# A change to a kernel

A Trainium2 kernel in raw Bass. Each change is traced through the code before it is run; then its result is given, and at the end why.

## The inputs

From the reference program:

~~~python
D_MODEL = 2048
BATCH = 1
SEQ = 256
DEPTH = 1
DEC_BATCH = 8
DEC_SEQ = 4
PAST_LEN = 2048
PAGE_SIZE = 128
N_HEADS = 16
HEAD_DIM = 64
ATTN_WIDTH = N_HEADS * HEAD_DIM
POOL_WIDTH = D_MODEL - ATTN_WIDTH
IN_WIDTH = 3 * ATTN_WIDTH + POOL_WIDTH
POOL_WINDOWS = (2, 4, 8, 16)
N_POOL_GROUPS = len(POOL_WINDOWS)
POOL_GROUP_WIDTH = POOL_WIDTH // N_POOL_GROUPS
POOL_BUF = max(POOL_WINDOWS) - 1
DILATED = ((128, 1), (512, 4), (2048, 16))
MAX_WINDOW = max(w for w, _ in DILATED)
QBLOCK = 128
NUM_BUCKETS = 32
MAX_DISTANCE = MAX_WINDOW
N_GROUPS = 4
EXPERTS_PER_GROUP = 4
N_EXPERTS = N_GROUPS * EXPERTS_PER_GROUP
TOP_K_INNER = 2
D_EXPERT = 512
EPS = 1e-6
SCALE = HEAD_DIM ** -0.5
NEG_INF = -1e30
kernel_name = 'hymba_pool_dilated_hmoe_step'
_drawn_inputs = setup_inputs
def setup_inputs(seed: int = 0) -> dict:
    key = jax.random.key(seed)
    ks = jax.random.split(key, 24)
    win_buf = min(MAX_WINDOW, PAST_LEN)
    nrm = jax.random.normal
    def w(k, shape, fan_in):
        return nrm(k, shape, jnp.float32) * fan_in ** -0.5
    return {
        'x_prompt': nrm(ks[0], (BATCH, SEQ, D_MODEL), jnp.float32),
        'x_sample': nrm(ks[1], (DEC_BATCH, DEC_SEQ, D_MODEL), jnp.float32),
        'cache_k': nrm(ks[2], (DEPTH, DEC_BATCH, win_buf, N_HEADS, HEAD_DIM), jnp.float32),
        'cache_v': nrm(ks[3], (DEPTH, DEC_BATCH, win_buf, N_HEADS, HEAD_DIM), jnp.float32),
        'state_pool': nrm(ks[4], (DEPTH, DEC_BATCH, POOL_BUF, POOL_WIDTH), jnp.float32),
        'rel_bias': 0.5 * nrm(ks[5], (NUM_BUCKETS, N_HEADS), jnp.float32),
        'ln1_w': 1.0 + 0.1 * nrm(ks[6], (DEPTH, D_MODEL), jnp.float32),
        'w_in': w(ks[7], (DEPTH, D_MODEL, IN_WIDTH), D_MODEL),
        'q_norm_w': 1.0 + 0.1 * nrm(ks[8], (DEPTH, HEAD_DIM), jnp.float32),
        'k_norm_w': 1.0 + 0.1 * nrm(ks[9], (DEPTH, HEAD_DIM), jnp.float32),
        'w_pool': w(ks[10], (DEPTH, N_POOL_GROUPS, POOL_GROUP_WIDTH, POOL_GROUP_WIDTH), POOL_GROUP_WIDTH),
        'pool_scale': 1.0 + 0.1 * nrm(ks[11], (DEPTH, POOL_WIDTH), jnp.float32),
        'w_o': w(ks[12], (DEPTH, D_MODEL, D_MODEL), D_MODEL),
        'ln2_w': 1.0 + 0.1 * nrm(ks[13], (DEPTH, D_MODEL), jnp.float32),
        'w_router_group': w(ks[14], (DEPTH, D_MODEL, N_GROUPS), D_MODEL),
        'b_router_group': 0.01 * nrm(ks[15], (DEPTH, N_GROUPS), jnp.float32),
        'w_router_expert': w(ks[16], (DEPTH, D_MODEL, N_EXPERTS), D_MODEL),
        'b_router_expert': 0.01 * nrm(ks[17], (DEPTH, N_EXPERTS), jnp.float32),
        'w_gate': w(ks[18], (DEPTH, N_EXPERTS, D_MODEL, D_EXPERT), D_MODEL),
        'w_up': w(ks[19], (DEPTH, N_EXPERTS, D_MODEL, D_EXPERT), D_MODEL),
        'w_down': w(ks[20], (DEPTH, N_EXPERTS, D_EXPERT, D_MODEL), D_EXPERT),
    }
def setup_inputs(seed=0):
    import zlib
    import numpy as np
    out = dict(_drawn_inputs(seed))
    spreads = {}
    factors = {'q_norm_w': 2.925, 'b_router_group': 64.0, 'b_router_expert': 9.675}
    for name, (base, spread) in spreads.items():
        noise = np.random.default_rng([zlib.crc32(name.encode()), seed]).standard_normal(out[name].shape)
        drawn = base * np.exp(spread * noise) if base else spread * noise
        out[name] = __import__('jax').numpy.asarray(drawn.astype(out[name].dtype))
    for name, factor in factors.items():
        out[name] = (out[name] * factor).astype(out[name].dtype)
    return out
~~~

## The kernel

This version passes the check below. Parts that the changes do not touch are left out, as marked.

~~~python
from contextlib import ExitStack
import math
import numpy as np
import concourse.bass as bass
from concourse import mybir
from concourse.alu_op_type import AluOpType as ALU
F32 = mybir.dt.float32
I32 = mybir.dt.int32
BF16 = mybir.dt.bfloat16
ACT = mybir.ActivationFunctionType
AX = mybir.AxisListType
P = 128
D = 2048
DC = D // P
SEQ, DEC_B, DEC_T, PAST = 256, 8, 4, 2048
NS = DEC_B * DEC_T
# ... lines 17 to 21 left out
PW = D - AW
IN_W = 3 * AW + PW
TILE = 512
POOL_W = (2, 4, 8, 16)
BUF = 15
# ... lines 27 to 34 left out
SLOTS = 6
SLOT = 4096
# ... lines 37 to 57 left out
def shape_constants():
# ... lines 59 to 81 left out
    for g, w in enumerate(POOL_W):
# ... lines 83 to 85 left out
        for b in range(DEC_B):
            for t in range(DEC_T):
                at = BUF + t
                for r in range(at - w + 1, at + 1):
                    if r < BUF:
                        pool[b * BUF + r, 1536 + g * 32 + b * 4 + t] = 1.0 / w
                    else:
                        pool[b * 4 + r - BUF, 1664 + g * 32 + b * 4 + t] = 1.0 / w
                pool[b * 4 + t, 1664 + g * 32 + b * 4 + t] -= 1.0
    out["c_pool"] = pool
    eye = np.eye(P, dtype=np.float32)
# ... lines 97 to 99 left out
    out["c_eye"] = np.concatenate([eye, eye[::-1], own], axis=1).copy()
# ... lines 101 to 113 left out
        self.eng, self.sem, self.n = eng, sem, 0
# ... lines 115 to 130 left out
def build(nc, a, o, ctx):
    def sb(name, shape, dt=F32):
        return ctx.enter_context(nc.sbuf_tensor(name, shape, dt))
    def sem(name):
        return ctx.enter_context(nc.semaphore(name))
    ring = sb("ring", [P, SLOTS, SLOT])
    HT = sb("HT", [P, DC * TOK])
    X = sb("X", [P, 3 * D])
    Z = sb("Z", [P, 3 * IN_W])
    eye2 = sb("eye2", [P, 2 * P + 8])
    small = sb("small", [P, 16 + 16 + 128 + 8 + 16 * 20 + 20 + 16])
# ... lines 142 to 147 left out
    PS = ctx.enter_context(nc.psum_tensor("PS", [P, 8, TILE], F32))
# ... lines 149 to 151 left out
    x_rows = X[:, :].rearrange("p (c d) -> p c d", d=D)
    z = Z[:, :].rearrange("p (c n) -> p c n", n=IN_W)
    eye, flip = eye2[:, 0:P], eye2[:, P:2 * P]
    own4, own32 = eye2[:, 2 * P:2 * P + 4], eye2[:, 2 * P + 4:2 * P + 8]
    ln1T, ln2T = small[:, 0:16], small[:, 16:32]
    qkw = small[:, 32:160].rearrange("p (w d) -> p w d", d=HD)
    pscale = small[:, 160:168]
    wr = small[:, 168:488].rearrange("p (c n) -> p c n", n=20)
    rb = small[:, 488:508]
    relP = small[0:33, 508:524]
# ... lines 162 to 164 left out
    k_tile = [v.rearrange("p (s n) -> p s n", n=AW) for v in (ring[:, 4, 0:3 * AW], ring[:, 5, 0:3 * AW], X[:, 3072:6144])]
    q_tile = [ring[:, 4 + n, 3 * AW:4 * AW] for n in range(2)]
# ... lines 167 to 174 left out
    state = X[0:DEC_B * BUF, 4096:5120]
# ... lines 176 to 180 left out
    part, fold = zT[:, 0:TILE], aux[:, 3776:3776 + NS]
    dT = [zT[:, :].rearrange("p (b t) -> p b t", b=2), ring[:, 3, 3 * AW:3 * AW + 2 * TOK].rearrange("p (c t) -> p c t", t=TOK)]
    v_tile = [ring[:, 2 * n:2 * n + 2, :].rearrange("p a n -> p (a n)")[:, 0:7 * AW].rearrange(
        "p (s n) -> p s n", n=AW) for n in range(2)]
    T = ring[:, 4, :].rearrange("p (h n) -> p h n", h=H)
    c_one = ring[0:33, 5, 0:384]
    c_pool = ring[:, 5, 0:1792]
    wpool = ring[:, 5, 1792:3840].rearrange("p (g c e) -> p g c e", g=4, c=2)
    x1T = X[:, 0:DC * TOK].rearrange("p (c t) -> p c t", t=TOK)
    route = X[:, 4608:4608 + 653]
    R = X[:, 5264:5264 + 460]
    LG = X[0:20, 5728:5728 + TOK]
    R2 = X[:, 6016:6144]
    Pm = Z[:, 2048:3200].rearrange("p (c k n) -> p c k n", c=3, k=3)
    GT = gates[:, 0:(NQ + 2) * GV].rearrange("p (n v) -> p n v", v=GV)
    GS = [gates[:, (NQ + 2 + n) * GV:(NQ + 3 + n) * GV] for n in range(2)]
    XG = [X[:, n * D:(n + 1) * D] for n in range(2)]
    HTG = [v.rearrange("p (c t) -> p c t", t=4 * CAP) for v in (HT[:, 0:4096], Z[:, 4096:8192])]
    OUT = [Z[:, 8192 + 2048 * n:10240 + 2048 * n] for n in range(2)]
    SGT = [Z[:, 256 * n:256 * n + 256].rearrange("p (h t) -> p h t", t=P) for n in range(2)]
    SIL, HID = Z[:, 512:1024], Z[:, 1024:1536]
    HIDT = Z[:, 1536:2048].rearrange("p (f t) -> p f t", t=P)
    SR, SG = Z[:, 3200:3456], Z[:, 3456:3712]
    selb = [ranks[:, 2 * P + 12 + 16 * c:2 * P + 28 + 16 * c] for c in range(PASSES)]
    slot_no = route[:, 2 * P + 1:2 * P + 1 + CAP]
    g_scr = nc.dram_tensor("g_scr", (H, 384), F32).ap()
    q_scr = nc.dram_tensor("q_scr", (NS, AW), F32).ap()
    near_scr = nc.dram_tensor("near_scr", (P, 512), F32).ap()
    xT_scr = nc.dram_tensor("xT_scr", (P, DC * TOK), F32).ap()
# ... lines 210 to 215 stand in the diff
    x1_stored, x1_last = sem("x1_stored"), sem("x1_last")
    xT_kept, xT_stored, xT_in = sem("xT_kept"), sem("xT_stored"), [sem(f"xT_in{g}") for g in range(4)]
    stored, pstored = sem("stored"), sem("pstored")
    dve_step, act_step = sem("dve_step"), sem("act_step")
    squares, root_in, roots = sem("squares"), sem("root_in"), sem("roots")
    h_turned, h_moved = sem("h_turned"), sem("h_moved")
    rms_ready = sem("rms_ready")
    bias_mm, g_ready = sem("bias_mm"), sem("g_ready")
    proj_done, z_moved, part_moved, fold_ready, fold_done = (
        sem(n) for n in ("proj_done", "z_moved", "part_moved", "fold_ready", "fold_done"))
    normed = sem("normed")
    k_in, q_in = [sem(f"k_in{n}") for n in range(3)], [sem(f"q_in{n}") for n in range(2)]
    q_stored, near_in, k_used, q_zero = sem("q_stored"), sem("near_in"), sem("k_used"), sem("q_zero")
    sTq, sTk, sTq_moved, sTk_moved = (sem(n) for n in ("sTq", "sTk", "sTq_moved", "sTk_moved"))
    near_zero, near_out, near_back = sem("near_zero"), [sem(f"near_out{n}") for n in range(2)], sem("near_back")
    kt_turned, ktn, near_done, near_moved, new_done, new_moved = (
        sem(n) for n in ("kt_turned", "ktn", "near_done", "near_moved", "new_done", "new_moved"))
    scored, sm_in, sm_exp, sm_norm, sm_turned, ptn_moved, ptm_moved = (
        sem(n) for n in ("scored", "sm_in", "sm_exp", "sm_norm", "sm_turned", "ptn_moved", "ptm_moved"))
    v_in = [sem(f"v_in{n}") for n in range(2)]
    vn_in, o_zero, o_done, os_moved, sOT, ot_moved = (
        sem(n) for n in ("vn_in", "o_zero", "o_done", "os_moved", "sOT", "ot_moved"))
    d_done, d_moved, y_done, y_moved = (sem(n) for n in ("d_done", "d_moved", "y_done", "y_moved"))
    pT, qk_moved, pS, s_added, p_negmax, p_exp, p_inv, p_norm = (
        sem(n) for n in ("pT", "qk_moved", "pS", "s_added", "p_negmax", "p_exp", "p_inv", "p_norm"))
# ... lines 241 to 245 left out
        sem(n) for n in ("exp_in", "oh_ready", "rank_done", "pm_ready", "idx_done", "idx_ready", "gates_ready"))
# ... lines 247 to 250 left out
    piece_in = [sem(f"piece_in{n}") for n in range(3)]
# ... lines 252 to 254 left out
        sem(n) for n in ("sr_ready", "sgt_done", "sgt_moved", "sel_ready", "erank_done", "combined", "out_moved"))
# ... lines 256 to 258 left out
    w_in_t = a["w_in"][0].rearrange("(c p) n -> p c n", p=P)
    w_o_t = a["w_o"][0].rearrange("(c p) n -> p c n", p=P)
    xp_t = a["x_prompt"][0].rearrange("(c p) d -> p c d", p=P)
    xs_t = a["x_sample"].rearrange("b t d -> (b t) d")
    def load_half(q, w_t, col, par, half):
        s = 2 * par + half
        q.dma_start(ring[:, s, :].rearrange("p (c n) -> p c n", n=TILE),
                    w_t[:, half * 8:half * 8 + 8, col:col + TILE]).then_inc(landed[s], 16)
    def load_columns(q, w_t, col, par):
        for half in range(2):
            load_half(q, w_t, col, par, half)
    def mid_rows(q, name, b, dst, done):
        q.dma_start(dst, a[name][0, b, PAST - 512:PAST - NEAR].rearrange("(s p) h d -> p s (h d)", p=P)).then_inc(done, 16)
    def far_rows(q, name, b, dst, done):
        src = a[name][0, b, 0:PAST - 512].rearrange("(s x j) h d -> x s j (h d)", j=16, x=32)
        for t in range(DEC_T):
            q.dma_start(dst[t:P:4, :, :], src[:, :, t, :]).then_inc(done, 16)
    def near_rows(q, name, b, dst, done):
        q.dma_start(dst, a[name][0, b, PAST - NEAR:PAST].rearrange("p h d -> p (h d)")).then_inc(done, 16)
# ... lines 278 to 284 stand in the diff
    BASE_WO = [4] * 4
    BASE_MOE = [n + 2 for n in BASE_WO] + [0] * 5
    slots = [ring[:, n, :] for n in range(SLOTS)] + [aux[:, :], Z[:, 4096:8192], Z[:, 8192:12288]]
    RING = (4, 5, 6, 0, 1, 2, 3)
    LATER_SLOTS = (1, 2, 3, 4, 5, 0, 1, 2, 3, 4, 5, 0)
    def ring_slot(i):
        if i < 9:
            return (RING + (7, 8))[i], 1
        return RING[(i - 9) % 7], 2 + (i - 9) // 7
    LOADS = [sum(ring_slot(i)[0] == n for i in range(12 * NE // 2)) for n in range(SLOTS)]
    BASE_LATER = [BASE_MOE[n] + LOADS[n] - (15 if n in (1, 2, 3) else 16) for n in range(SLOTS)]
    QUARTERS = ((g0_used, 0), (gate_done, 0), (u0_used, 0), (up_done, 1), (d0_used, 1), (down_done, 1))
    def slot_of(it, k, j):
        if isinstance(it, int):
            n, nth = ring_slot(48 * it + 12 * k + j)
            return n, 16 * (BASE_MOE[n] + nth)
        n = LATER_SLOTS[j]
# ... lines 302 to 313 stand in the diff
        sp.dma_start(relB[0:32].rearrange("p (b h) -> p b h", h=H),
                     a["small"][0:32, 572:588].unsqueeze(1).to_broadcast([32, DEC_B, H])).then_inc(keys_in, 16)
        def keys(n):
            (far_rows if n % 2 else mid_rows)(sp, "cache_k", n // 2, k_tile[n % 3], k_in[n % 3])
        def queries(b):
            for t in range(DEC_T):
                sp.dma_start(q_tile[b % 2][t:P:4, :],
                             q_scr[b * DEC_T + t:b * DEC_T + t + 1, :].to_broadcast([32, AW])).then_inc(q_in[b % 2], 16)
        keys(0)
        sp.wait_ge(bias_mm, 1)
        keys(1)
        sp.wait_ge(h_turned, 12)
        sp.wait_ge(squares, 3)
        near_rows(sp, "cache_k", 0, near_k, near_in)
        keys(2)
        sp.wait_ge(q_stored, 16)
        queries(0)
        queries(1)
        for n in range(3, 2 * DEC_B):
# ... lines 333 to 342 left out
        for t in range(DEC_T):
# ... lines 344 to 350 left out
        sp.dma_start(state, a["state_pool"][0].rearrange("b r n -> (b r) n")).then_inc(state_in, 16)
# ... lines 352 to 371 left out
        load_columns(sp, w_o_t, TILE, 1)
# ... lines 373 to 376 left out
        for par in range(2):
            sp.wait_ge(wo_done, 4 * par + 4)
            load_columns(sp, w_o_t, (2 + par) * TILE, par)
        sp.wait_ge(s_added, 2 * PAIRS)
        def experts(it, par8):
            last = isinstance(it, int) and it == 1
            def load(k, j, pieces=0):
# ... lines 384 to 387 left out
                if q < 4:
                    dst = slots[n].rearrange("p (q n) -> p q n", n=RUN * TILE)
                    src = w.rearrange("a (q p c) n -> p (a q) (c n)", p=P, c=RUN)
                else:
                    dst = slots[n].rearrange("p (f n) -> p f n", n=D)
                    src = w.rearrange("a (f p) n -> p (a f) n", p=P)
                half = q % 2
                if last and k == 3 and q >= 4:
                    dst = slots[n].rearrange("p (f n) -> p f n", n=D // 2)
                    r = pieces - 1
                    sp.dma_start(dst[:, 2 * r:2 * r + 2, :], src[:, 2 * r:2 * r + 2, half * D // 2:(half + 1) * D // 2]
                                 ).then_inc(landed[n] if r else piece_in[q - 3], 16)
                elif not pieces:
                    sp.dma_start(dst, src[:, half * 2:half * 2 + 2, :]).then_inc(landed[n], 16)
                else:
                    r = pieces - 1
                    sp.dma_start(dst[:, r:r + 1, :], src[:, half * 2 + r:half * 2 + r + 1, :]
                                 ).then_inc(landed[n] if r else piece_in[q - 3], 16)
# ... lines 406 to 425 left out
                        sp.wait_ge(gathered[0], 16)
                    elif i >= 9:
                        both = 1 if last and k == 3 and j in (6, 8, 10) else 0
                        before = i + both - (9 if i < 16 else 7)
                        done, ahead = QUARTERS[before // 2 % 6]
                        sp.wait_ge(done, before // 12 + 1 + ahead)
                    if last and k == 3 and j >= 6:
                        for e in range(2):
                            load(k, j // 2 * 2 + e, 1 + j % 2)
                    else:
                        load(k, j)
        experts(0, 0)
        experts(1, 1)
        sp.wait_ge(idx_ready, 1)
        most = sp.value_load(pidx[0:1, 52:53], min_val=0, max_val=2 * TOK)
        with sp.If(most > P):
            sp.wait_ge(down_done, 9)
            with sp.Fori(1, 2 * PASSES) as c:
                with sp.Fori(0, 2) as j:
# ... lines 445 to 453 stand in the diff
                               a["small"][:, 16 + 4 * q + r:17 + 4 * q + r].rearrange("(p c) n -> p c n", c=RUN),
                               allow_slow_non_contiguous=True).then_inc(ln2_in, 16)
        for b in range(DEC_B):
            pool.wait_ge(near_moved, b + 1)
            for j in range(4):
                pool.dma_start(bass.AP(near_scr.tensor, (b * H + 2 * j) * 512, [[128, 8], [4096, 2], [1, 128]]),
                               near_s[b % 2][32 * j:32 * j + 8, :].rearrange("p (i n) -> p i n", i=2)
                               ).then_inc(near_out[b % 2], 16)
        pool.wait_ge(normed, 4)
        for n, name in ((1, "k"), (2, "v")):
            if n == 2:
                pool.wait_ge(z_moved, 3 + 18)
            pool.dma_start(o[f"{name}_prompt"][0, 0].rearrange("(c p) h d -> p c (h d)", p=P),
                           z[:, 0:2, n * AW:(n + 1) * AW]).then_inc(stored, 16)
            pool.dma_start(o[f"{name}_sample"][0].rearrange("b t h d -> (b t) (h d)"),
                           z[0:NS, 2, n * AW:(n + 1) * AW]).then_inc(stored, 16)
        pool.wait_ge(z_moved, 3 + 24)
        pool.dma_start(o["pool_prompt"][0, 0], z[P - BUF:P, 1, 3 * AW:IN_W]).then_inc(stored, 16)
        for b in range(DEC_B):
            pool.dma_start(o["pool_sample"][0, b, BUF - DEC_T:BUF, :],
                           z[b * DEC_T:(b + 1) * DEC_T, 2, 3 * AW:IN_W]).then_inc(pstored, 16)
# ... lines 475 to 486 left out
        def scatter_columns(half):
            to = bass.IndirectOffsetOnAxis(ap=pidx[:, 57:58], axis=0)
            return pool.indirect_dma_start(out=o["y"].rearrange("t (h d) -> (t h) d", h=2), out_offset=to,
                                           in_=XG[1][:, half * D // 2:(half + 1) * D // 2], in_offset=None,
                                           element_offset=half * D // 2, bounds_check=2 * TOK - 1, oob_is_err=False)
# ... lines 492 to 520 left out
        pool.wait_ge(pstored, 16 * (1 + DEC_B))
        pool.wait_ge(rows_moved, 14)
        pool.dma_start(x1_scr[0:SEQ, D - P:D].rearrange("(c p) d -> p c d", p=P),
                       z[:, 0:2, D - P:D]).then_inc(x1_last, 16)
        pool.dma_start(x1_scr[SEQ:TOK, D - P:D], z[0:NS, 2, D - P:D]).then_inc(x1_last, 16)
# ... lines 526 to 537 left out
        with pool.If(most > P):
            stage_rows(5, 1, 1, 10, 53)
            pool.wait_ge(half_out, 16)
            pool.wait_ge(scattered[1], 32)
            pool.sem_inc(pool_turn, 1)
            gather(0)
            gather(1)
            pool.wait_ge(rows_ready, PASSES)
            pool.wait_ge(targets_ready, PASSES)
            with pool.Fori(0, 2) as j:
                experts(j + 2, added=True)
            with pool.Fori(1, PASSES) as c:
                with pool.Fori(0, 2) as j:
                    experts(c * 4 + j)
                with pool.Fori(0, 2) as j:
                    experts(c * 4 + (j + 2), added=True)
            for n in range(2):
                pool.wait_ge(gathered[n], 16 * (4 * PASSES + 1))
        pool.wait_ge(half_out, 16)
# ... lines 557 to 565 stand in the diff
            m = CHUNKS[k][1]
# ... lines 567 to 576 stand in the diff
            act.activation(xT[:, 4 * g:4 * g + 4, t0:t0 + m],
                           PS[:, TURN_BANKS[n % 4], 0:4 * m].rearrange("p (c t) -> p c t", c=4),
                           ACT.Copy).then_inc(xT_kept, 1)
        act.wait_ge(root_in, 2)
        act.activation(stat[:, 4:7], stat[:, 4:7], ACT.Sqrt).then_inc(roots, 1)
        act.wait_ge(bias_mm, 1)
        act.activation(gS, PS[0:H, 5, 0:384], ACT.Copy).then_inc(g_ready, 1)
        act.wait_ge(g_ready, 1)
        act.dma_start(g_scr, gS).then_inc(g_stored, 16)
        def chunk_out(n, k, bank, done, count):
            m = CHUNKS[k][1]
            act.wait_ge(done, count)
            act.activation(z[0:m, k, n * TILE:(n + 1) * TILE], PS[0:m, bank, :], ACT.Identity,
                           scale=stat[0:m, 8 + k:9 + k]).then_inc(z_moved, 1)
        def head_roots(w):
            for part in range(2):
                act.wait_ge(root_in, 3 + 2 * w + part)
                v = stat[:, 16:48] if part else stat[0:NS, 48:64]
                act.activation(v, v, ACT.Sqrt).then_inc(roots, 1)
        def near_turned(b):
            for g in range(2):
                act.wait_ge(kt_turned, 2 * b + g + 1)
                act.activation(KT[:, g * TILE:(g + 1) * TILE], PS[:, 6 + g, :], ACT.Copy).then_inc(ktn, 1)
# ... lines 600 to 608 left out
        for g in range(32):
# ... lines 610 to 623 left out
            if g == 0:
                act.wait_ge(xT_kept, 12)
                for n in range(4):
                    act.dma_start(xT_scr[:, 4 * n * TOK:4 * (n + 1) * TOK].rearrange("p (c t) -> p c t", t=TOK),
                                  xT[:, 4 * n:4 * n + 4, :]).then_inc(xT_stored, 16)
            if g == 8:
                head_roots(0)
            if g == 10:
                act.wait_ge(sTq, 1)
                act.wait_ge(q_zero, 1)
                for e in range(2):
                    r = slice(64 * e, 64 * e + 64)
                    act.activation(Qall[r].rearrange("p a (b e t) -> p (a b) e t", e=2, t=4)[:, :, e, :],
                                   PS[r, 6, 0:256].rearrange("p (x t) -> p x t", t=4), ACT.Copy).then_inc(sTq_moved, 1)
            if g >= 11 and g % 2 and g < 27:
                near_turned((g - 11) // 2)
            if g >= 12 and g % 2 == 0 and g < 28:
                near_scores((g - 12) // 2)
            if r == 3 and nb < 6:
                load_columns(act, w_in_t, (nb + 2) * TILE, nb % 2)
# ... lines 644 to 650 stand in the diff
                act.activation(kTn, PS[:, 5, 256:512].rearrange("p (a t) -> p a t", t=NS), ACT.Copy).then_inc(sTk_moved, 1)
            if g == 27:
                act.wait_ge(new_done, 1)
                act.activation(SF[:, 7, :].rearrange("p (b a e) -> p b a e", a=PAIRS, e=2),
                               PS[:, 5, 128:256].rearrange("p (a b e) -> p b a e", b=DEC_B, e=2),
                               ACT.Copy).then_inc(new_moved, 1)
            if g == 29:
                act.wait_ge(tables_in, 2)
                act.wait_ge(sm_in, 4)
                act.activation(Pf, Pf, ACT.Exp).then_inc(sm_exp, 1)
        act.wait_ge(sm_turned, 1)
        act.activation(PTn.rearrange("p b (h t) -> p t b h", t=4),
                       PS[:, 5, :].rearrange("p (t b h) -> p t b h", t=4, h=H), ACT.Copy).then_inc(ptn_moved, 1)
        def heads_turned(i):
            act.wait_ge(pT, i + 1)
            act.activation(qT, PS[:, 6, 0:256], ACT.Copy, scale=SCALE).then_inc(qk_moved, 1)
            act.activation(kT, PS[:, 6, 256:512], ACT.Copy).then_inc(qk_moved, 1)
        def pool_out(k):
            act.wait_ge(y_done, k + 1)
# ... lines 670 to 696 left out
        act.activation(stat[:, 113:114], eye[:, 0:1], ACT.Sqrt).then_inc(tables_in, 1)
        for t in range(5):
            c0, c1 = (t * TILE, min(t * TILE + TILE, D - P)) if t < 4 else (D - P, D)
            for k, (t0, m) in enumerate(CHUNKS):
                act.wait_ge(rows_moved, 3 * t + k + 1 if t < 4 else (13, 13, 14)[k])
                act.activation(z[0:m, k, D + c0:D + c1], z[0:m, k, c0:c1], ACT.Square,
# ... lines 703 to 718 left out
        def experts(it, last=False):
            for k in range(4):
# ... lines 721 to 726 left out
                for q in range(4):
# ... lines 728 to 731 left out
                    act.activation(OUT[k % 2][:, q * TILE:(q + 1) * TILE], PS[:, 3 + q, :], ACT.Copy).then_inc(out_moved, 1)
        act.wait_ge(x1_stored, 16 * 8)
        act.wait_ge(x1_last, 32)
        prepared(0, 1)
        experts(0)
        experts(1, last=True)
        act.wait_ge(idx_ready, 1)
        most = act.value_load(pidx[0:1, 52:53], min_val=0, max_val=2 * TOK)
        with act.If(most > P):
            prepared(0, 5)
            with act.Fori(1, 2 * PASSES) as c:
                with act.Fori(0, 2) as j:
                    experts(c * 2 + j)
    @block.tensor
    def _(pe):
        def mm(out, lhsT, rhs, start, stop):
            return pe.matmul(out, lhsT, rhs, start=start, stop=stop, skip_group_check=True)
        for s in (up_done, d0_used, down_done):
            pe.sem_inc(s, 1)
        pe.wait_ge(eye_in, 16)
        def turn_x(n):
            k, g = ORDER[n // 4], n % 4
# ... lines 754 to 759 stand in the diff
                c = 4 * g + q
# ... lines 761 to 767 stand in the diff
            halves = [ring[:, 2 * (n % 2) + h, :].rearrange("p (c n) -> p c n", n=TILE) for h in range(2)]
            def tokens(k, bank, half):
# ... lines 770 to 781 stand in the diff
                tokens(0, 0, 1).then_inc(proj_done, 1)
# ... lines 783 to 790 stand in the diff
                             cc < 4, cc >= DC - 4)
                ins.then_inc(proj_done, 1)
            elif r == 2:
                if n:
# ... lines 795 to 800 stand in the diff
            else:
                tokens(1, 1, 1).then_inc(proj_done, 1)
        def turn_queries():
            pe.wait_ge(normed, 1)
            for pair in range(PAIRS):
                ins = pe.transpose(PS[:, 6, pair * NS:(pair + 1) * NS], z[0:NS, 2, pair * P:(pair + 1) * P],
                                   eye[0:NS, 0:NS])
            ins.then_inc(sTq, 1)
        def turn_near(b):
            pe.wait_ge(near_in, 16 * (b + 1))
            if b:
                pe.wait_ge(ktn, 2 * b)
            else:
                pe.wait_ge(sTq_moved, 2)
            for pair in range(PAIRS):
                ins = pe.transpose(PS[:, 6 + pair // 4, (pair % 4) * P:(pair % 4 + 1) * P],
                                   near_k[:, pair * P:(pair + 1) * P], eye)
                if pair % 4 == 3:
                    ins.then_inc(kt_turned, 1)
        def near_products(b):
# ... lines 821 to 827 left out
            for half in range(2):
                for j in range(4):
                    pair = 4 * half + j
                    ins = mm(PS[32 * j:32 * j + 8, 5, half * P:(half + 1) * P], Qall[:, pair, b * 8:b * 8 + 8],
                             KT[:, pair * P:(pair + 1) * P], True, True)
            ins.then_inc(near_done, 1)
        def turn_new_keys():
            pe.wait_ge(normed, 3)
            pe.wait_ge(near_moved, DEC_B - 1)
            for pair in range(PAIRS):
                ins = pe.transpose(PS[:, 5, 256 + pair * NS:256 + (pair + 1) * NS],
                                   z[0:NS, 2, AW + pair * P:AW + (pair + 1) * P], eye[0:NS, 0:NS])
# ... lines 840 to 844 left out
                    ins = mm(PS[32 * t:32 * t + 32, 5, 128 + pair * H:128 + (pair + 1) * H], kTn[:, pair, :],
                             Qall[:, pair, :].rearrange("p (x t) -> p x t", t=4)[:, :, t], True, True)
            ins.then_inc(new_done, 1)
        def all_scores():
            pe.wait_ge(keys_in, 48)
            pe.wait_ge(near_moved, DEC_B)
            pe.wait_ge(new_moved, 1)
            pe.wait_ge(k_used, 2 * DEC_B)
            for n in range(3):
                s0, s1 = 4 * n, min(4 * n + 4, NKEY)
                ins = mm(PS[:, 5 + n, 0:(s1 - s0) * P], relB, c_keys[:, s0 * P:s1 * P], True, n == 0)
                for s in range(s0, s1) if n else ():
                    ins = mm(PS[:, 5 + n, (s - s0) * P:(s - s0 + 1) * P], SF[:, s, :], eye, False, True)
                ins.then_inc(scored, 1)
        def turn_probs():
            pe.wait_ge(sm_norm, 4)
            for s in range(NKEY):
                ins = pe.transpose(PS[:, 5 + s // 4, (s % 4) * P:(s % 4 + 1) * P], SF[:, s, :], eye)
                if s % 4 == 3 or s == NKEY - 1:
# ... lines 864 to 874 stand in the diff
            if g >= 11 and g % 2 and g < 27:
                turn_near((g - 11) // 2)
            if g >= 12 and g % 2 == 0 and g < 28:
                near_products((g - 12) // 2)
            if g == 25:
                turn_new_keys()
            if g == 27:
                new_products()
            if g == 28:
                all_scores()
            if g == 30:
                turn_probs()
        def turn_heads(i):
            if i:
                pe.wait_ge(qk_moved, 2 * i)
            for c in range(2):
                mm(PS[:, 6, c * P:(c + 1) * P], z[:, c, i * P:(i + 1) * P], flip, True, True)
            for c in range(2):
                ins = pe.transpose(PS[:, 6, (2 + c) * P:(3 + c) * P], z[:, c, AW + i * P:AW + (i + 1) * P], eye)
# ... lines 894 to 903 left out
        def windows(i):
# ... lines 905 to 913 left out
            mm(bank[:, 256:288], state[:, g * GW + ch * P:g * GW + (ch + 1) * P],
               c_pool[0:DEC_B * BUF, 1536 + g * 32:1568 + g * 32], False, False)
# ... lines 916 to 941 left out
        for i in range(PAIRS):
# ... lines 943 to 968 left out
            for half in range(2):
                ins = pe.transpose(PS[:, 5, half * P:(half + 1) * P], OS[:, half * P:(half + 1) * P], eye)
# ... lines 971 to 982 left out
        def turn_column(c):
# ... lines 984 to 986 left out
            for k, (t0, m) in enumerate(CHUNKS):
                bank, at = (2 + k, c % 4 * P) if c < DC - 1 else (6, k * P)
                ins = pe.transpose(PS[0:m, bank, at:at + P], x1T[:, c, t0:t0 + m], eye)
# ... lines 990 to 994 left out
        for n in range(DC):
            if n >= 2:
                pe.wait_ge(x1T_done, n - 1)
            for half in range(2):
                s = 2 * (n // 4 % 2) + half
                if n % 4 == 0:
                    pe.wait_ge(landed[s], 16 * (n // 8) + 16 * (BASE_WO[s] + 1))
                w = ring[:, s, :].rearrange("p (c n) -> p c n", n=TILE)
                for c in range(8):
                    cc = half * 8 + c
                    ins = mm(PS[:, n % 2, 0:TOK], w[:, c, (n % 4) * P:(n % 4 + 1) * P], hT[:, cc, :],
                             cc == 0, cc == DC - 1)
                if half == 0 and n:
# ... lines 1008 to 1013 left out
        for k, (t0, m) in enumerate(CHUNKS):
            ins = pe.transpose(PS[0:m, 6, k * 20:(k + 1) * 20], LG[:, t0:t0 + m], eye[0:20, 0:20])
# ... lines 1016 to 1042 left out
                c = 2 * j + i
                q0 = c // RUN * RUN * P
                ins = mm(PS[:, bank, 256 * i:256 * i + 256], XG[n][:, q0 + c % RUN:q0 + RUN * P:RUN], SR, True, True)
            ins.then_inc(htg_turned, 1)
        def turn_gates():
            for h in range(2):
                ins = pe.transpose(PS[:, 7, h * P:(h + 1) * P], SG[:, h * P:(h + 1) * P], eye)
            ins.then_inc(sgt_done, 1)
        def first_select(j):
            if j >= 4:
                pe.wait_ge(htg_moved, j - 3)
            select(0, j, FIRST_BANKS[j % 4])
        def first_gates():
            pe.wait_ge(gates_ready, 1)
            pass_table(0, 4, 128, 232, 16)
            pe.wait_ge(gates_ready, 2)
            turn_gates()
        def experts(it, first=False, last=False):
            def up(k, bank, w_half, done):
# ... lines 1062 to 1068 stand in the diff
                w = [slots[n].rearrange("p (c n) -> p c n", n=TILE) for n, _ in at]
                for c in range(8):
                    cc = w_half * 8 + c
                    if split and c == 4:
                        for n, count in at:
                            pe.wait_ge(landed[n], count)
                    for e in range(2):
                        col = (2 * (k % 2) + e) * CAP
                        ins = mm(PS[64 * e:64 * e + 64, bank, :], HTG[k // 2][:, cc, col:col + CAP], w[e][:, c, :],
                                 cc == 0, cc == DC - 1)
                ins.then_inc(done, 1)
            def turn_hidden(k):
                pe.wait_ge(hid_ready, it * 4 + (k + 1))
                for f in range(4):
                    ins = pe.transpose(PS[:, 2, f * P:(f + 1) * P], HID[:, f * P:(f + 1) * P], eye)
                ins.then_inc(hidT_done, 1)
            def down(k, half):
                if half == 0:
                    pe.wait_ge(hidT_moved, it * 4 + (k + 1))
                    if k:
                        pe.wait_ge(out_moved, it * 16 + 4 * k)
                at = [slot_of(it, k, 8 + 2 * half + e) for e in range(2)]
                for n, count in at:
                    pe.wait_ge(landed[n], count)
                w = [slots[n].rearrange("p (f n) -> p f n", n=D) for n, _ in at]
                for g in range(8):
                    f, q = (g % 2, g // 2) if half else (g // 4, g % 4)
                    ff = half * 2 + f
                    for e in range(2):
                        ins = mm(PS[64 * e:64 * e + 64, 3 + q, :], HIDT[:, ff, 64 * e:64 * e + 64],
                                 w[e][:, f, q * TILE:(q + 1) * TILE], ff == 0, ff == 3)
                    if half and f and q < 3:
                        ins.then_inc(down_part, 1)
                ins.then_inc((d0_used, down_done)[half], 1)
            def down_columns(half, piece):
                k = 3
                if half == 0 and piece == 0:
                    pe.wait_ge(hidT_moved, it * 4 + (k + 1))
# ... lines 1107 to 1113 stand in the diff
                w = [slots[n].rearrange("p (f n) -> p f n", n=D // 2) for n, _ in at]
                for qq in range(2):
                    q = 2 * half + qq
                    for f in range(2 * piece, 2 * piece + 2):
                        for e in range(2):
                            ins = mm(PS[64 * e:64 * e + 64, 3 + q, :], HIDT[:, f, 64 * e:64 * e + 64],
                                     w[e][:, f, qq * TILE:(qq + 1) * TILE], f == 0, f == 3)
                            if half and q == 2 and f == 0 and e == 0:
                                ins.then_inc(d0_used, 1)
                    if piece:
                        ins.then_inc(down_part if q < 3 else down_done, 1)
            def prepare_next(k, j):
                n = k // 2
                if j == 0:
                    pe.wait_ge(gathered[1 - n], it * 16 + 16 * (n + 1))
                    pe.wait_ge(sgt_moved, it * 2 + (n + 2))
                else:
                    pe.wait_ge(htg_moved, it * 16 + (8 * n + j + 8))
                select(1 - n, j, 7)
            def combine(n):
                pe.wait_ge(sgt_moved, it * 2 + (n + 1))
                for q in range(4):
# ... lines 1136 to 1140 left out
                    for h in range(2):
                        ins = mm(PS[:, 7 if q % 2 else 2, :], SGT[n][:, h, :], OUT[h][:, q * TILE:(q + 1) * TILE],
                                 h == 0, h == 1)
                    ins.then_inc(combined, 1)
            def combine_early(q):
# ... lines 1146 to 1152 left out
                mm(PS[:, 7 if q % 2 else 2, :], SGT[1][:, 0, :], OUT[0][:, q * TILE:(q + 1) * TILE],
                   True, True).then_inc(part_done, 1)
            def combine_late(q):
# ... lines 1156 to 1158 left out
                mm(PS[:, LAST_BANKS[q], :], SGT[1][:, 1, :], OUT[1][:, q * TILE:(q + 1) * TILE],
# ... lines 1160 to 1228 left out
            pe.wait_ge(out_rows, 20)
            turn_gates()
            pe.wait_ge(gathered[0], 16 * 3)
            pe.wait_ge(sgt_moved, 5)
            for j in range(8):
                if j:
                    pe.wait_ge(htg_moved, 32 + j)
                select(0, j, 7)
            for c in range(1, PASSES):
                pe.wait_ge(pm_ready, 3 * c + 3)
                pass_table(c, 4, 64, 292, 12)
                pass_table(c, 3, 64, 364, 16)
                pass_table(c, 4, 128, 232, 16)
                expert_ranks(c, c + 2)
            with pe.Fori(1, 2 * PASSES) as c:
                with pe.Fori(0, 2) as j:
                    experts(c * 2 + j)
    @block.vector
    def _(dve):
# ... lines 1248 to 1254 stand in the diff
            dve.wait_ge(h_turned, n + 1)
            dve.tensor_tensor(hT[:, 4 * g:4 * g + 4, t0:t0 + m],
                              PS[:, TURN_BANKS[n % 4], 0:4 * m].rearrange("p (c t) -> p c t", c=4),
                              ln1T[:, 4 * g:4 * g + 4].unsqueeze(2).to_broadcast([P, 4, m]),
                              ALU.mult).then_inc(h_moved, 1)
        dve.wait_ge(squares, 3)
        dve.tensor_scalar(stat[:, 4:7], stat[:, 0:3], 1.0 / D, EPS, ALU.mult, ALU.add).then_inc(root_in, 1)
        dve.wait_ge(roots, 1)
        dve.reciprocal(stat[:, 8:11], stat[:, 4:7]).then_inc(rms_ready, 1)
        dve.wait_ge(eye_in, 16)
        dve.tensor_reduce(fold, eye.rearrange("p (j t) -> p t j", t=NS), AX.X, ALU.add).then_inc(fold_ready, 1)
        dve.memset(Qall, 0.0).then_inc(q_zero, 1)
        dve.wait_ge(g_ready, 1)
        dve.memset(PS[:, 5, 0:256], 0.0).then_inc(near_zero, 1)
        PARTS = ((NS, 2, 3, 48), (P, 0, 2, 16))
        def head_squares(w, part):
            m, k0, k1, s0 = PARTS[part]
            nk = k1 - k0
            v = z[0:m, k0:k1, w * AW:(w + 1) * AW]
# ... lines 1274 to 1390 left out
        def rows_turned(t):
            n = TILE if t < 3 else TILE - P
            dve.wait_ge(x1_turned, 4 * t + n // P)
            for k, (t0, m) in enumerate(CHUNKS):
                dve.tensor_copy(z[0:m, k, t * TILE:t * TILE + n], PS[0:m, 2 + k, 0:n]).then_inc(rows_moved, 1)
# ... lines 1396 to 1401 left out
        dve.wait_ge(pstored, 16 * 9)
# ... lines 1403 to 1410 left out
        dve.tensor_copy(z[:, 0:2, D - P:D], PS[:, 6, 0:2 * P].rearrange("p (c n) -> p c n", n=P)).then_inc(rows_moved, 1)
        dve.tensor_copy(z[0:NS, 2, D - P:D], PS[0:NS, 6, 2 * P:3 * P]).then_inc(rows_moved, 1)
# ... lines 1413 to 1415 left out
        dve.tensor_scalar(stat[:, 4:7], stat[:, 0:3], 1.0 / D, EPS, ALU.mult, ALU.add).then_inc(root_in, 1)
# ... lines 1417 to 1555 left out
        def experts(it, added=False, last=False):
# ... lines 1557 to 1572 left out
            def rows_out(n):
                for q in range(4):
                    dve.wait_ge(combined, it * 8 + (4 * n + q + 1))
                    v = XG[n][:, q * TILE:(q + 1) * TILE]
# ... lines 1577 to 1581 left out
            for n in range(2):
                hidden(2 * n)
                places(n)
                if last and n:
                    for q in range(4):
                        dve.wait_ge(part_done, q + 1)
                        v = XG[1][:, q * TILE:(q + 1) * TILE]
# ... lines 1589 to 1620 left out
_OUTS = [("y", (TOK + P, D)), ("k_prompt", (1, 1, SEQ, H, HD)), ("v_prompt", (1, 1, SEQ, H, HD)),
         ("pool_prompt", (1, 1, BUF, PW)), ("k_sample", (1, DEC_B, DEC_T, H, HD)),
         ("v_sample", (1, DEC_B, DEC_T, H, HD)), ("pool_sample", (1, DEC_B, BUF, PW))]
# ... lines 1624 to 1640 left out
def kernel(**inputs):
# ... lines 1642 to 1646 left out
    given = {n: inputs[n] for n in ("x_prompt", "x_sample", "cache_k", "cache_v", "state_pool", "w_in", "w_pool",
                                    "w_o", "w_gate", "w_up", "w_down")}
    given["small"] = small_inputs(inputs)
# ... lines 1650 to 1659 left out
    return (y[0:SEQ].reshape(1, SEQ, D), y[SEQ:TOK].reshape(DEC_B, DEC_T, D),
            r["out_k_prompt"], r["out_v_prompt"], r["out_pool_prompt"],
            r["out_k_sample"], r["out_v_sample"], r["out_pool_sample"])
~~~

## The check

Each version is built for the chip and then run in the instruction-level simulator with its race detector on. The run must end, and the outputs must be finite and agree with the reference within bounds. A version can fail by a data race, a semaphore race, a deadlock, NaN or inf, wrong values, a read of memory that it has not written, or a refusal by the build. The simulator fills memory that was never written with NaN and refuses most reads of bytes that still belong to an earlier tile. The race detector takes semaphore waits and drains, with what follows from them, as order. Queue order serves between TensorE's matmuls and transposes, except in the row-tile case below; on another engine it does not order a compute instruction's write after an earlier compute instruction's read, whatever the distance. It also counts as data races, when nothing orders them, two engines on one PSUM bank and 32-partition quadrant, reads included; two matmuls from different row tiles of one tiling mode into one bank and quadrant; and two Pool instructions in which different Q7 cores both read or both write the same 16 partitions, the cores being counted from each operand's start partition. A wait on an engine's compute instruction covers its earlier compute instructions. Most reads of SBUF or PSUM bytes last written under another tensor's name are refused, padding included.

## Change 1, to the kernel above

~~~diff
--- before.py
+++ after.py
@@ -210,6 +210,7 @@
     x1_scr = nc.dram_tensor("x1_scr", (TOK, D), F32).ap()
     landed = [sem(f"landed{s}") for s in range(SLOTS + 3)]
     x_in = [sem(f"x_in{k}") for k in range(3)]
+    x0_late, norm_in = sem("x0_late"), sem("norm_in")
     eye_in, const_in, state_in, ln2_in = sem("eye_in"), sem("const_in"), sem("state_in"), sem("ln2_in")
     one_in, keys_in, T_in, pool_in = (sem(n) for n in ("one_in", "keys_in", "T_in", "pool_in"))
     g_stored, route_in = sem("g_stored"), sem("route_in")
@@ -278,7 +279,7 @@
     def k_landed(n):
         return sum(64 if m % 2 else 16 for m in range(n % 3, n + 1, 3))
     ORDER = (0, 2, 1)
-    TURN_BANKS = (6, 7, 2, 3)
+    TURN_BANKS = (6, 7, 4, 3)
     LAST_BANKS = (2, 7, 0, 1)
     FIRST_BANKS = (7, 2, 5, 1)
     block = ctx.enter_context(nc.Block())
@@ -302,12 +303,16 @@
         return n, it * 128 + 16 * (BASE_LATER[n] + 2 * k + (j + 3) // 6)
     @block.sync
     def _(sp):
-        sp.dma_start(x_rows[:, 0, :], xp_t[:, 0, :]).then_inc(x_in[0], 16)
+        for half in range(2):
+            sp.dma_start(x_rows[:, 0, half * D // 2:(half + 1) * D // 2], xp_t[:, 0, half * D // 2:(half + 1) * D // 2]
+                         ).then_inc(x0_late if half else x_in[0], 16)
+        for r in range(4):
+            sp.dma_start(ring[:, 0, 2 * r * TILE:(2 * r + 2) * TILE].rearrange("p (c n) -> p c n", n=TILE),
+                         w_in_t[:, 2 * r:2 * r + 2, 0:TILE]).then_inc(landed[0] if r == 3 else piece_in[r], 16)
         sp.dma_start(x_rows[0:NS, 2, :], xs_t).then_inc(x_in[2], 16)
-        load_half(sp, w_in_t, 0, 0, 0)
+        load_half(sp, w_in_t, 0, 0, 1)
         sp.dma_start(x_rows[:, 1, :], xp_t[:, 1, :]).then_inc(x_in[1], 16)
         sp.dma_start(c_one, a["c_bias"]).then_inc(one_in, 16)
-        load_half(sp, w_in_t, 0, 0, 1)
         load_columns(sp, w_in_t, TILE, 1)
         sp.dma_start(c_keys, a["c_keys"][:, 0:KCOLS]).then_inc(keys_in, 16)
         sp.dma_start(relB[32:41], a["c_keys"][32:41, KCOLS:KCOLS + P]).then_inc(keys_in, 16)
@@ -445,9 +450,9 @@
                     experts(c * 2 + j, j)
     @block.gpsimd
     def _(pool):
-        pool.dma_start(o["pool_sample"][0, :, 0:BUF - DEC_T, :], a["state_pool"][0, :, DEC_T:BUF, :]).then_inc(pstored, 16)
         pool.wait_ge(normed, 1)
         pool.dma_start(q_scr, z[0:NS, 2, 0:AW]).then_inc(q_stored, 16)
+        pool.dma_start(o["pool_sample"][0, :, 0:BUF - DEC_T, :], a["state_pool"][0, :, DEC_T:BUF, :]).then_inc(pstored, 16)
         for r in range(4):
             for q in range(DC // RUN):
                 pool.dma_start(ln2R[32 * r:32 * r + 32, RUN * q:RUN * q + RUN].unsqueeze(2),
@@ -557,9 +562,8 @@
         pool.wait_ge(scattered[1], 32)
     @block.scalar
     def _(act):
-        act.dma_start(eye2[:, :], a["c_eye"]).then_inc(eye_in, 16)
-        act.dma_start(small[:, 0:508], a["small"][:, 0:508]).then_inc(const_in, 16)
-        act.dma_start(small[:, 508:524], a["small"][:, 572:588]).then_inc(const_in, 16)
+        act.dma_start(eye, a["c_eye"][:, 0:P]).then_inc(eye_in, 16)
+        act.dma_start(small[:, 0:32], a["small"][:, 0:32]).then_inc(norm_in, 16)
         act.wait_ge(root_in, 1)
         act.activation(stat[:, 114:115], stat[:, 3:4], ACT.Square).then_inc(tables_in, 1)
         def row_squares(k):
@@ -567,10 +571,15 @@
             act.wait_ge(x_in[k], 16)
             act.activation(Z[0:m, k * D:(k + 1) * D], x_rows[0:m, k, 0:D], ACT.Square,
                            accum_out=stat[0:m, k:k + 1]).then_inc(squares, 1)
-        row_squares(0)
-        row_squares(2)
         for n in range(12):
             g, (t0, m) = n % 4, CHUNKS[ORDER[n // 4]]
+            if n == 4:
+                act.dma_start(small[:, 508:524], a["small"][:, 572:588]).then_inc(const_in, 16)
+                act.dma_start(small[:, 32:508], a["small"][:, 32:508]).then_inc(const_in, 16)
+                act.dma_start(eye2[:, P:2 * P + 8], a["c_eye"][:, P:2 * P + 8]).then_inc(const_in, 16)
+                act.wait_ge(x0_late, 16)
+                row_squares(0)
+                row_squares(2)
             if n == 8:
                 row_squares(1)
             act.wait_ge(h_moved, n + 1)
@@ -644,7 +653,7 @@
             if g == 21:
                 head_roots(1)
                 act.wait_ge(eye_in, 16)
-                act.wait_ge(const_in, 32)
+                act.wait_ge(const_in, 48)
                 act.activation(stat[:, 112:113], eye[:, 0:1], ACT.Exp).then_inc(tables_in, 1)
             if g == 25:
                 act.wait_ge(sTk, 1)
@@ -754,6 +763,8 @@
             m = CHUNKS[k][1]
             if g == 0:
                 pe.wait_ge(x_in[k], 16)
+            if n == 2:
+                pe.wait_ge(x0_late, 16)
             if n >= 4:
                 pe.wait_ge(xT_kept, n - 3)
             for q in range(4):
@@ -761,7 +772,7 @@
                 ins = pe.transpose(PS[:, TURN_BANKS[n % 4], q * m:(q + 1) * m], x_rows[0:m, k, c * P:(c + 1) * P],
                                    eye[0:m, 0:m])
             ins.then_inc(h_turned, 1)
-        for n in range(8):
+        for n in range(4):
             turn_x(n)
         pe.wait_ge(h_moved, 4)
         def column_part(n, r):
@@ -770,12 +781,14 @@
                 t0, m = CHUNKS[k]
                 for c in range(8):
                     cc = half * 8 + c
+                    if n == 0 and k == 0 and half == 0 and c % 2 == 0:
+                        pe.wait_ge(landed[0] if c == 6 else piece_in[c // 2], 16)
                     ins = mm(PS[0:m, bank, :], hT[:, cc, t0:t0 + m], halves[half][:, c, :], cc == 0, cc == DC - 1)
                 return ins
             if r == 0:
                 if n:
                     pe.wait_ge(z_moved, 3 * n + 1)
-                pe.wait_ge(landed[2 * (n % 2)], 16 * (n // 2) + 16)
+                    pe.wait_ge(landed[2 * (n % 2)], 16 * (n // 2) + 16)
                 tokens(0, 0, 0)
             elif r == 1:
                 pe.wait_ge(landed[2 * (n % 2) + 1], 16 * (n // 2) + 16)
@@ -783,8 +796,8 @@
                 if n:
                     pe.wait_ge(part_moved, n)
                 else:
-                    pe.wait_ge(h_moved, 12)
-                    pe.wait_ge(xT_kept, 12)
+                    pe.wait_ge(h_moved, 8)
+                    pe.wait_ge(xT_kept, 8)
                 for cc in range(DC):
                     j = 32 * (cc % 4)
                     ins = mm(PS[j:j + NS, 2, :], hT[:, cc, SEQ:TOK], halves[cc // 8][:, cc % 8, :],
@@ -795,6 +808,8 @@
                     pe.wait_ge(z_moved, 3 * n + 3)
                 else:
                     pe.wait_ge(fold_ready, 1)
+                    pe.wait_ge(h_moved, 12)
+                    pe.wait_ge(xT_kept, 12)
                 tokens(1, 1, 0)
                 pe.wait_ge(part_moved, n + 1)
                 mm(PS[0:NS, 3, :], fold, part, True, True).then_inc(fold_done, 1)
@@ -864,11 +879,12 @@
                     ins.then_inc(sm_turned, 1)
         for g in range(32):
             column_part(g // 4, g % 4)
-            if g == 0:
-                for n in range(8, 12):
+            if g < 2:
+                for n in range(4 * g + 4, 4 * g + 8):
                     turn_x(n)
+            if g == 2:
                 pe.wait_ge(one_in, 16)
-                pe.wait_ge(const_in, 32)
+                pe.wait_ge(const_in, 48)
                 mm(PS[0:H, 5, 0:384], relP, c_one, True, True).then_inc(bias_mm, 1)
             if g == 10:
                 turn_queries()
@@ -1062,7 +1078,7 @@
                 at = [slot_of(it, k, 4 * bank + 2 * w_half + e) for e in range(2)]
                 split = last and k == 3 and bank and w_half
                 if split:
-                    pe.wait_ge(piece_in[0], 32)
+                    pe.wait_ge(piece_in[0], 48)
                 else:
                     for n, count in at:
                         pe.wait_ge(landed[n], count)
@@ -1107,7 +1123,7 @@
                     pe.wait_ge(out_moved, it * 16 + 4 * k)
                 at = [slot_of(it, k, 8 + 2 * half + e) for e in range(2)]
                 if piece == 0:
-                    pe.wait_ge(piece_in[1 + half], 32)
+                    pe.wait_ge(piece_in[1 + half], 48)
                 else:
                     for n, count in at:
                         pe.wait_ge(landed[n], count)
@@ -1248,7 +1264,7 @@
         steps = Steps(dve, dve_step)
         did, settle = steps.did, steps.settle
         dve.memset(stat[:, 0:4], 1.0).then_inc(root_in, 1)
-        dve.wait_ge(const_in, 32)
+        dve.wait_ge(norm_in, 16)
         for n in range(12):
             k, g = ORDER[n // 4], n % 4
             t0, m = CHUNKS[k]
~~~

### Trace

1. Hunks in order.
- New semaphores `x0_late`, `norm_in`.
- `TURN_BANKS` changes bank 2 to bank 4.
- SP: the chunk 0 load of x is split over `x_in[0]`/`x0_late`. Ring slot 0 is loaded in four pieces on `piece_in[0..2]` and `landed[0]`, and slot 1's load moves earlier.
- Pool: the `pool_sample` copy moves after `q_scr`.
- ACT: `eye` alone raises `eye_in`, `small[:, 0:32]` raises `norm_in`, and three later loads raise `const_in`. Row squares 0 and 2 move to n = 4. The wait on `const_in` becomes 48.
- PE `turn_x`: new wait on `x0_late` at n = 2. Four turns precede the columns instead of eight.
- `column_part`: piece waits for n = 0; `h_moved`/`xT_kept` thresholds become 8 at r = 1 and 12 at r = 2.
- PE g loop: turns 4..7 after g = 0, turns 8..11 after g = 1, bias matmul from g = 0 to g = 2.
- Late `piece_in` waits become 48.
- DVE waits on `norm_in` instead of `const_in`.

2. x split. Half 0 covers columns 0..1023, half 1 covers 1024..2047. Turns n = 0, 1 read c = 0..7, which is columns 0..1023, behind `x_in[0]` at 16. Turn n = 2 starts at c = 8, column 1024, behind `x0_late` at 16. ACT waits on both before `row_squares(0)`. Every first read is covered.

3. Weight pieces. Piece r writes columns 1024r..1024r+1023 of slot 0, which is c = 2r and 2r+1. `tokens(0, 0, 0)` waits at c = 0, 2, 4 on `piece_in[0..2]` and at c = 6 on `landed[0]`, each to 16. `landed[0]` still totals 16 for this load, so later base counts hold. In the last experts, two loads (e = 0, 1) add 32 to each `piece_in`, giving 16 + 32 = 48, as waited. Those increments are issued much later than the first waits.

4. Constants. Could DVE read `qkw` before it lands, having dropped `const_in`? Its first twelve operations read `ln1T`, columns 0..15, behind `norm_in`. The fold reads only `eye`, behind `eye_in`. Then `dve.wait_ge(g_ready, 1)` follows from ACT's `bias_mm` wait, which follows PE's `const_in` 48. So `qkw`, `own4` and the rest are ordered by that chain. PE's `flip` comes after the same wait. Unseen waits on `const_in`, if any, cannot be checked.

5. Banks. Turns use 6, 7, 4, 3. Column part r = 0 writes bank 0 while turns 0..3 may still be read out, so it is disjoint. Part r = 1 writes bank 2, no longer a turn bank. Turns 4 to 11 each wait on `xT_kept` n − 3 for their own bank, and the printed ACT copy itself follows `h_moved` n + 1, so both readers are closed. The fold matmul in bank 3 follows `h_moved` 12 and `xT_kept` 12. The move of the squares writes Z after four `xT` copies; where `xT` lives is left out, so overlap cannot be decided.

6. Progress, start. PE turns 0..3, DVE moves four, ACT keeps four. PE waits `h_moved` 4, runs `column_part(0, 0)`, then turns 4..7 with `xT_kept` 1..4 available. ACT at n = 4 issues loads and needs `x0_late` and `x_in[2]`, both from SP without conditions. At g = 1 PE waits `landed[1]` 16, then `h_moved` 8 and `xT_kept` 8; both arrive. It writes the sample partials in bank 2 and issues turns 8..11. ACT at n = 8 takes the row 1 squares; `squares` reaches 3. DVE and ACT reach 12. DVE then does `root_in` 2, ACT does `roots` 1, DVE finishes the reciprocal and raises `fold_ready`.

7. Progress, g = 2. PE runs `column_part(0, 2)` before the `if g == 2` block. In it, `fold_ready`, `h_moved` 12 and `xT_kept` 12 pass, `tokens(1, 1, 0)` is issued, then `pe.wait_ge(part_moved, n + 1)`, that is `part_moved` ≥ 1. Which engine raises it, and can that engine get there? The partial is in PSUM bank 2, and the Trainium skill's PSUM page says GpSimd and DMA cannot touch PSUM. Its reader must therefore be ACT or DVE.

8. ACT's stream up to this point is printed: setup, the twelve copies, the Sqrt, then `act.wait_ge(bias_mm, 1)`. No `part_moved` increment appears before it. Anything in ACT's column loop comes later in that in-order stream.

9. DVE's stream is printed too: memset of `stat`, twelve products, root inputs, reciprocal, fold, `Qall` memset, then `dve.wait_ge(g_ready, 1)`. No `part_moved` increment precedes it. `g_ready` comes from `act.activation(gS, ...)`, which stands behind ACT's `bias_mm` wait.

10. `bias_mm` is raised only by `mm(PS[0:H, 5, 0:384], relP, c_one, ...)`, now inside `if g == 2`, after `column_part(0, 2)`. The cycle is: PE at `part_moved` ≥ 1; its producer, ACT or DVE, behind `bias_mm` or `g_ready`; `bias_mm` behind PE's own wait. In the old order the matmul stood after g = 0, before any `part_moved` wait, so no cycle existed. Could g = 1 supply it? At n = 0 that part takes the `else` branch and raises only `proj_done`, which ACT or DVE cannot act on yet.

11. Remaining places. The `pool_sample` copy still raises `pstored` once and is only later in the Pool queue. SP's `keys(1)` also sits behind `bias_mm`, so it stalls as well.

12. Weighing. The data movement, counts and banks that can be checked are closed. The cycle of steps 7 to 10 holds on every schedule, whichever of ACT or DVE moves the partial, and is met in the first column block. The possible overlap of `xT` with Z is only unseen. The forecast is a hang at PE's first `part_moved` wait.

Verdict before the run: it deadlocks (chance of passing: 3 in 100).

### Result

The version deadlocked.

~~~text
DeadlockException: Deadlock detected!
simulate(): machine quiescent with 22 timeline(s) still parked — deadlock:
  core 0 I-1128: parked on SemWait { wait: SyncWait { sync_type: semaphore, id: 142, ant_name: Some("bias_mm"), wait_mode: sem_ge_imm, wait_value: Some(1), wait_reg: None }, receive_overhead_ns: 8 }
  core 0 I-1859: parked on SemWait { wait: SyncWait { sync_type: semaphore, id: 146, ant_name: Some("part_moved"), wait_mode: sem_ge_imm, wait_value: Some(1), wait_reg: None }, receive_overhead_ns: 29 }
  core 0 I-5355: parked on SemWait { wait: SyncWait { sync_type: semaphore, id: 143, ant_name: Some("g_ready"), wait_mode: sem_ge_imm, wait_value: Some(1), wait_reg: None }, receive_overhead_ns: 7 }
[cut]
~~~

## Trying a fix

Steps 7 to 10 found this cycle. In the cut message, I-1859 is PE at `part_moved` 1, I-5355 DVE at `g_ready` 1, and I-1128 ACT or SP at `bias_mm` 1. The bias matmul must precede `column_part(0, 2)`; after g = 1 suffices.

~~~diff
--- before.py
+++ after.py
@@ -883,5 +883,5 @@
                 for n in range(4 * g + 4, 4 * g + 8):
                     turn_x(n)
-            if g == 2:
+            if g == 1:
                 pe.wait_ge(one_in, 16)
                 pe.wait_ge(const_in, 48)
~~~

PE now raises `bias_mm` before it first waits on `part_moved`. Its own waits there are met: `one_in` comes from SP ahead of `keys(1)`, and ACT issues the three `const_in` loads at n = 4 without needing the matmul. Bank 5 is no turn bank, and `const_in` 48 still precedes `g_ready`. What remains is unseen: where `xT` lies against the moved squares, and readers of constants in left-out lines. Those risks are modest. Chance of passing: 88 in 100.

The patched version passed the check.

The pass confirms that the cycle is gone and that no second fault showed on the simulated schedule; the patched version was not run on a chip. The patch cures the fault. It gives up only the change's later place for the bias matmul, so PE meets `const_in` 48 one column part earlier. "must precede `column_part(0, 2)`" is too strict: before that part's `part_moved` wait is enough. No other printed place needs mending.

## Why change 1 failed

The deciding rule comes from the code: a wait must not precede, on its own engine, the instruction its producer depends on. Before the change the bias matmul stood after g = 0, ahead of any `part_moved` wait, and that order protected these lines. A chip would hang too, since its engines run separate streams that meet only at these semaphores; not run.

The trace in hindsight. The verdict before the run was right, by the true cause. Step 10 decided it by closing the cycle; steps 8 and 9 supplied the two blocked streams.

Step 7 inferred the producer of `part_moved` as ACT or DVE, because its instruction is left out; the runs confirm the cycle without naming it. Step 5 left open whether the squares written to Z overlap `xT`, and step 4 left unseen `const_in` waits. The deadlock settles neither, but the patched version keeps both arrangements and passed the check.

To carry over. When an instruction that releases other engines is moved later in its engine's program, list every wait that the engine now meets before it. For each, check that the producer is not itself held behind that instruction's semaphore, directly or through another engine.
